# A change to a kernel

A Trainium2 kernel in raw Bass. Each change is traced through the code before it is run; then its result is given, and at the end why.

## The inputs

From the reference program:

~~~python
D_MODEL = 1024
BATCH = 1
SEQ = 256
DEPTH = 2
DEC_BATCH = 8
DEC_SEQ = 4
PAST_LEN = 256
PAGE_SIZE = 128
HEAD_DIM = 64
BLK = 128
ROPE_THETA = 10000.0
LN_EPS = 1e-5
RMS_EPS = 1e-6
TINY = 1e-30
ALPHA = (2 * DEPTH) ** 0.25
BETA = (8 * DEPTH) ** -0.25
N_EVEN = (DEPTH + 1) // 2
N_ODD = DEPTH // 2
HG_HEADS = 8
HG_DK = 64
HG_DV = 64
HG_CHUNK = 64
NSA_HEADS = 8
NSA_KV_HEADS = 2
NSA_GROUP = NSA_HEADS // NSA_KV_HEADS
CMP_BLOCK = 32
SEL_BLOCK = 64
SEL_RATIO = SEL_BLOCK // CMP_BLOCK
SEL_TOPN = 8
SEL_FORCE = 1e4
NSA_WINDOW = 512
EVEN_SPLITS = (HG_HEADS * HG_DK, HG_HEADS * HG_DK, HG_HEADS * HG_DV, HG_HEADS * HG_DV,
               NSA_HEADS * HEAD_DIM, 2 * NSA_KV_HEADS * HEAD_DIM, 2 * NSA_KV_HEADS * HEAD_DIM,
               2 * NSA_KV_HEADS * HEAD_DIM, 3 * NSA_HEADS)
EVEN_IN = sum(EVEN_SPLITS)
EVEN_MIX = HG_HEADS * HG_DV + NSA_HEADS * HEAD_DIM
DIL_HEADS = 16
DIL_CONFIGS = ((128, 1), (512, 4), (2048, 16))
DIL_MAX_WINDOW = 2048
PEER_HEADS = 8
~~~

The reference program's inputs, by name, type and shape:

~~~text
x_prompt: float32 [1, 256, 1024]
x_sample: float32 [8, 4, 1024]
state_hgrn: float32 [1, 8, 8, 64, 64]
cache_cmp_kv: float32 [1, 20, 128, 2, 2, 64]
cache_slc_kv: float32 [1, 20, 128, 2, 2, 64]
cache_win_kv: float32 [1, 8, 256, 2, 2, 64]
cache_dil_kv: float32 [1, 8, 256, 2, 16, 64]
page_table: int32 [8, 2]
hg_gamma: float32 [3, 512]
even_w_in: float32 [1, 1024, 3352]
even_w_out: float32 [1, 1024, 1024]
hg_norm_g: float32 [1, 512]
nsa_cmp_pe: float32 [1, 32, 2, 64]
odd_w_in: float32 [1, 1024, 3072]
odd_w_out: float32 [1, 1024, 1024]
ln_mix_g: float32 [2, 1024]
ln_mix_b: float32 [2, 1024]
peer_w_q: float32 [2, 1024, 2048]
peer_sub_keys: float32 [2, 8, 2, 128, 128]
peer_u: float32 [2, 16384, 1024]
peer_v: float32 [2, 16384, 1024]
ln_ffn_g: float32 [2, 1024]
ln_ffn_b: float32 [2, 1024]
~~~

## The kernel

This version passes the check below. Parts that the changes do not touch are left out, as marked.

~~~python
from contextlib import ExitStack
import numpy as np
import concourse.bass as bass
from concourse import mybir
F32 = mybir.dt.float32
U32 = mybir.dt.uint32
I32 = mybir.dt.int32
ALU = mybir.AluOpType
ACT = mybir.ActivationFunctionType
AX = mybir.AxisListType.X
D = 1024
KC = D // 128
SEQ = 256
DEC_B, DEC_T = 8, 4
NS = DEC_B * DEC_T
# ... lines 16 to 18 left out
NTOK = SEQ + NS
ROWS = (128, 128, NS)
TILES = len(ROWS)
DEPTH = 2
ALPHA = float((2 * DEPTH) ** 0.25)
LN_EPS, RMS_EPS, TINY = 1e-5, 1e-6, 1e-30
HD = 64
SCALE = HD ** -0.5
HG = 8
KV, GR = 2, 4
# ... lines 29 to 32 left out
HP = HEADS // 2
DIL = ((128, 1), (512, 4), (2048, 16))
PH, PK, NK = 8, 16, 128
EXPERTS = NK * NK
SLOTS = PH * PK
RING = 8
GROUP = 2
# ... lines 40 to 42 left out
def shape_constants():
    half = HD // 2
# ... lines 45 to 68 left out
    tok = p % NS
# ... lines 70 to 86 left out
    at, cols = {}, []
# ... lines 88 to 103 left out
class Core:
    def __init__(self, nc, ctx):
        self.nc, self.ctx, self.serial, self.stage_sems = nc, ctx, 0, []
# ... lines 107 to 110 left out
        self.xT = self.sbuf("xT", [128, KC, NTOK])
        self.const = self.sbuf("const", list(CONST.shape))
        self.ps = ctx.enter_context(nc.psum_tensor("ps", [128, 8, 512], F32))
# ... lines 114 to 141 left out
    def sbuf(self, name, shape, dt=F32, ctx=None):
        self.serial += 1
        return (ctx or self.ctx).enter_context(self.nc.sbuf_tensor(f"{name}_{self.serial}", shape, dt))
# ... lines 145 to 151 left out
    def bank(self, b):
        return self.ps[:, b, :]
# ... lines 154 to 159 left out
SMP = slice(0, NS)
def cols(t):
    return slice(COL0[t], COL0[t] + ROWS[t])
# ... lines 163 to 190 left out
def alone(k, *stages, scalar=None, following=()):
    with k.nc.Block() as block:
        @block.tensor
        def _(pe):
            for stage in stages:
                for _ in stage.run("tensor", pe):
                    pass
        @block.vector
        def _(dve):
            for stage in stages:
                for _ in stage.run("vector", dve):
                    pass
        @block.scalar
        def _(act):
            for stage in scalar or stages:
                for _ in stage.run("scalar", act):
                    pass
        @block.gpsimd
        def _(pool):
            for stage in stages:
                if "gpsimd" in stage.parts:
                    stage.parts["gpsimd"](pool)
        @block.sync
        def _(sp):
            for part in ("early loads", "sync"):
                for stage in stages:
                    if part in stage.parts:
                        stage.parts[part](sp)
            for stage in following:
                stage.parts.pop("early loads")(sp)
ALL_BANKS = tuple(range(8))
SIDE_BANKS = tuple(range(2, 8))
def transposes(k, name, groups, banks=ALL_BANKS, loads=(), early=False):
    nc, nb = k.nc, len(banks)
    turned, v_out, s_out, loaded = [k.sem(name, n) for n in ("turned", "v_out", "s_out", "loaded")]
    ident = k.c("ident")
    stage = Stage(k, len(groups) + 1, 1.5)
    sizes = [(srcs[0].shape[0], int(np.prod(srcs[0].shape[1:]))) for srcs, _ in groups]
    outs = ((v_out, nc.vector.tensor_copy), (s_out, nc.scalar.copy))
    def out_view(i):
        (rows, width), (srcs, dst) = sizes[i], groups[i]
        flat = k.bank(banks[i % nb])[0:width, 0:rows * len(srcs)]
        if len(dst.shape) == 3:
            return flat.rearrange("p (a b) -> p a b", b=dst.shape[2])
        return flat
    @stage.on("early loads" if early else "sync")
    def _(sp):
        for dst, src in loads:
            sp.dma_start(dst, src).then_inc(loaded, 16)
    @stage.on("tensor")
    def _(pe):
        if loads:
            pe.wait_ge(loaded, 16 * len(loads))
        for i, (srcs, dst) in enumerate(groups):
            rows, width = sizes[i]
            j = i - nb
            if j >= 0:
                pe.wait_ge((v_out, s_out)[j % 2], j // 2 + 1)
            for n, src in enumerate(srcs):
                last = nc.tensor.transpose(k.bank(banks[i % nb])[0:width, n * rows:(n + 1) * rows], src, ident[0:rows, 0:rows])
            last.then_inc(turned, 1)
            yield
        yield
    def take_out(eng, side):
        done, copy = outs[side]
        yield
        for i in range(len(groups)):
            if i % 2 == side:
                eng.wait_ge(turned, i + 1)
                copy(groups[i][1], out_view(i)).then_inc(done, 1)
            yield
    stage.on("vector")(lambda dve: take_out(dve, 0))
    stage.on("scalar")(lambda act: take_out(act, 1))
    return stage
def transpose_x(k, name, tiles=(0, 1, 2), banks=ALL_BANKS):
    groups = []
    for t in tiles:
        for c in range(0, KC, 4):
            groups.append(([k.x[0:ROWS[t], t, (c + j) * 128:(c + j + 1) * 128] for j in range(4)],
                           k.xT[:, c:c + 4, cols(t)]))
    return transposes(k, name, groups, banks)
def project_rows(k, name, w, widths, out, wbuf, tiles=(0, 1, 2), banks=ALL_BANKS):
    nc, nb, slots = k.nc, len(banks), wbuf.shape[1]
    starts = [sum(widths[:i]) for i in range(len(widths))]
    w_v = w.rearrange("(c p) n -> p c n", p=128)
    landed = [k.sem(name, f"w_landed{i}") for i in range(slots)]
    half_done, product, v_out, s_out = [k.sem(name, n) for n in ("half_done", "product", "v_out", "s_out")]
    n_t = len(tiles)
    loads = [(j, half) for j in range(len(widths)) for half in range(2)]
    jobs = [(j, t) for j in range(len(widths)) for t in tiles]
    ticks = []
    for j in range(len(widths)):
        for half in range(2):
            for t in tiles:
                ticks += [[("multiply", j, half, t, sub)] for sub in range(2)]
# ... lines 286 to 288 left out
    def load(sp, i):
        j, half = loads[i]
        sp.dma_start(wbuf[:, i % slots, :, 0:widths[j]], w_v[:, 4 * half:4 * half + 4, starts[j]:starts[j] + widths[j]])\
          .then_inc(landed[i % slots], 16)
    @stage.on("early loads")
    def _(sp):
        for i in range(slots):
            load(sp, i)
    @stage.on("sync")
    def _(sp):
        for i in range(slots, len(loads)):
            sp.wait_ge(half_done, n_t * (i - slots + 1))
            load(sp, i)
    @stage.on("tensor")
    def _(pe):
        for tick in ticks:
            for what, *rest in tick:
                if what == "multiply":
                    j, half, t, sub = rest
                    i, load = jobs.index((j, t)), 2 * j + half
                    if sub == 0:
                        pe.wait_ge(landed[load % slots], 16 * (load // slots + 1))
                        if half == 0 and i >= nb:
                            pe.wait_ge((v_out, s_out)[(i - nb) % 2], (i - nb) // 2 + 1)
                    for c in (2 * sub, 2 * sub + 1):
                        last = nc.tensor.matmul(k.bank(banks[i % nb])[0:ROWS[t], 0:widths[j]], k.xT[:, 4 * half + c, cols(t)],
                                                wbuf[:, load % slots, c, 0:widths[j]],
                                                start=(half == 0 and c == 0), stop=(half == 1 and c == 3))
# ... lines 317 to 319 left out
    def take_out(eng, side, done, copy):
        for tick in ticks:
            for what, *rest in tick:
                if what == "leave" and rest[0] % 2 == side:
                    i = rest[0]
                    j, t = jobs[i]
                    eng.wait_ge(half_done, 2 * n_t * j + n_t + i % n_t + 1)
                    copy(out(j, t), k.bank(banks[i % nb])[0:ROWS[t], 0:widths[j]]).then_inc(done, 1)
            yield
# ... lines 329 to 338 stand in the diff
    n_cols, n_by = n // 128, len(by)
    stage = Stage(k, 2 * n_cols + 1, 0.7 + n_tok / 256)
    def load(sp, j):
        sp.dma_start(wbuf[:, j % slots, :, :], w_v[:, :, 256 * j:256 * (j + 1)]).then_inc(landed[j % slots], 16)
    @stage.on("early loads")
    def _(sp):
        for j in range(slots):
            load(sp, j)
    @stage.on("sync")
    def _(sp):
        for j in range(slots, n // 256):
            sp.wait_ge(product, 2 * (j - slots + 1))
            load(sp, j)
    @stage.on("tensor")
    def _(pe):
        for i in range(n_cols):
            j = i // 2
            if i % 2 == 0:
# ... lines 357 to 366 stand in the diff
        yield
    def take_out(eng, side, done, copy):
        for _ in range(2):
            yield
# ... lines 371 to 377 stand in the diff
    copies = {"vector": nc.vector.tensor_copy, "scalar": nc.scalar.copy}
    for side, engine in enumerate(by):
        stage.on(engine)(lambda eng, side=side, engine=engine: take_out(eng, side, outs[side], copies[engine]))
    return stage
def norm_first(k, z, stats, variance):
    nc, step = k.nc, k.dve_steps
    for h in range(2):
        step(nc.vector.bn_stats(stats[:, 6 * h:6 * h + 6], z[:, 512 * h:512 * (h + 1)]))
    step(nc.vector.bn_aggr(stats[:, 12:14], stats[:, 0:12]))
# ... lines 387 to 395 left out
def project_out_and_norm(k, name, catT, w_piece, gain, bias, w, gb, z, stats, tiles=(0, 1, 2), banks=ALL_BANKS):
    nc, slots = k.nc, w.shape[1]
    landed = [k.sem(name, f"w_landed{i}") for i in range(slots)]
    row_landed, used, variance, rooted = [k.sem(name, n) for n in ("rows_landed", "w_used", "variance", "rooted")]
    n_t, pieces = len(tiles), KC // 2
# ... lines 401 to 403 left out
    by_tile = slots >= pieces
    order = [(i, n) for n in range(n_t) for i in range(pieces)] if by_tile else [(i, n) for i in range(pieces) for n in range(n_t)]
    def bank(n, h):
        return k.bank(banks[2 * n + h])
    def load(sp, i):
        for dst, src in w_piece(i, w[:, i % slots]):
            sp.dma_start(dst, src).then_inc(landed[i % slots], 16)
    @stage.on("early loads")
    def _(sp):
        for i in range(slots):
            load(sp, i)
    @stage.on("sync")
    def _(sp):
        sp.dma_start(gb[:, 0, :], gain.partition_broadcast(128)).then_inc(row_landed, 16)
        sp.dma_start(gb[:, 1, :], bias.partition_broadcast(128)).then_inc(row_landed, 16)
        for i in range(slots, pieces):
            sp.wait_ge(used, i - slots + 1)
            load(sp, i)
    @stage.on("tensor")
    def _(pe):
        for i, n in order:
            t = tiles[n]
            if n == 0:
                pe.wait_ge(landed[i % slots], 16 * sum(per[j] for j in range(i % slots, i + 1, slots)))
            for h in range(2):
                for c in range(2):
                    last = nc.tensor.matmul(bank(n, h)[0:ROWS[t], :], catT[:, 2 * i + c, cols(t)],
                                            w[:, i % slots, c, 512 * h:512 * (h + 1)],
# ... lines 432 to 435 left out
        for _ in range(3 * n_t):
            yield
    @stage.on("vector")
    def _(dve):
        for _ in range(pieces * n_t * 2):
            yield
        dve.wait_ge(row_landed, 32)
        for n, t in enumerate(tiles):
            dve.wait_ge(used, pieces * (n + 1) if by_tile else pieces)
            r = ROWS[t]
            b = banks[2 * n]
# ... lines 447 to 456 left out
    def _(act):
        for _ in range(pieces * n_t * 2):
            yield
        for n, t in enumerate(tiles):
# ... lines 461 to 465 left out
def rotate(k, src, dst, tile_rows, heads, tmp):
    nc, step = k.nc, k.dve_steps
    t, r = tile_rows
    half = HD // 2
# ... lines 470 to 472 left out
    a, b, c, e = [tmp[0:r, i, 0:heads * half].rearrange("p (h d) -> p h d", d=half) for i in range(4)]
    nc.vector.tensor_tensor(a, s[:, :, 0:half], cos, ALU.mult)
    nc.vector.tensor_tensor(b, s[:, :, half:HD], sin, ALU.mult)
    nc.vector.tensor_tensor(c, s[:, :, 0:half], sin, ALU.mult)
    step(nc.vector.tensor_tensor(e, s[:, :, half:HD], cos, ALU.mult))
    nc.vector.tensor_tensor(d[:, :, 0:half], a, b, ALU.subtract)
    step(nc.vector.tensor_tensor(d[:, :, half:HD], c, e, ALU.add))
def attention(k, name, items, bufs, pairs=(0, 2), turn_banks=(4, 5)):
# ... lines 481 to 486 left out
    rounds = [(i, j) for i, it in enumerate(items) for j in range(len(it["parts"]))]
    rounds_of = {i: [r for r, (ii, _) in enumerate(rounds) if ii == i] for i in range(n_items)}
    leaving = [i for i, it in enumerate(items) if it["leave"]]
# ... lines 490 to 501 left out
    for i in range(n_items):
        ticks.append([("normalise", i)])
        scores(i + 2)
        ticks.append([("turn", rounds_of[i][0]), ("copy", rounds_of[i][0])])
        mask_and_exp(i + 2)
        for r in rounds_of[i]:
            count = len(items[i]["parts"][rounds[r][1]][2])
            for at in range(0, count, 8):
                ticks.append([("values", r, at, min(at + 8, count))])
                if at == 0 and r != rounds_of[i][-1]:
                    ticks[-1] = [("turn", r + 1), ("copy", r + 1)] + ticks[-1]
# ... lines 513 to 529 left out
    def _(pe):
# ... lines 531 to 537 left out
        def turn(r):
# ... lines 539 to 544 left out
            for g in range(it["groups"]):
                last = nc.tensor.transpose(k.bank(turn_banks[r % n_tb])[0:kn, g * 128:g * 128 + it["rows"]],
                                           view(i)[:, g, k0:k0 + kn], k.c("ident")[0:it["rows"], 0:it["rows"]])
            last.then_inc(turned, 1)
        def values(r, a, b):
            i, j = rounds[r]
            k0, kn, mms = items[i]["parts"][j]
            if a == 0:
                pe.wait_ge(copied, r + 1)
                before = sum(1 for n in leaving if n < i)
                if j == 0 and before:
                    pe.wait_ge(left, before)
            for out, lhsT, pick, start, stop in mms[a:b]:
                last = nc.tensor.matmul(out, lhsT, pick(probT[0:kn, r % 2, :]), start=start, stop=stop, skip_group_check=True)
# ... lines 559 to 611 left out
    def _(act):
# ... lines 613 to 619 left out
        def copy(r):
            i, j = rounds[r]
            it = items[i]
            kn, w = it["parts"][j][1], (it["groups"] - 1) * 128 + it["rows"]
            act.wait_ge(turned, r + 1)
            if r >= 2:
                act.wait_ge(summed, r - 1)
            nc.scalar.copy(probT[0:kn, r % 2, 0:w], k.bank(turn_banks[r % n_tb])[0:kn, 0:w]).then_inc(copied, 1)
# ... lines 628 to 635 left out
def attention_buffers(k, name, width, turned, ctx, items=3):
    return (k.sbuf(name + "_prob", [128, items, width], ctx=ctx), k.sbuf(name + "_probT", [128, 2, turned], ctx=ctx),
            k.sbuf(name + "_small", [128, 4, 3, 4], ctx=ctx))
class StateInputs:
# ... lines 640 to 644 left out
    def load(self, k, sp, gamma, state):
# ... lines 646 to 649 left out
def recurrence(k, h, hT, cat, inputs, fin, new, norm_g, state_prompt, state_sample):
# ... lines 651 to 658 left out
    with ExitStack() as ctx:
# ... lines 660 to 670 left out
        with nc.Block() as block:
            @block.tensor
            def _(pe):
                pe.wait_ge(inputs.landed, 16 * inputs.loads)
                nc.tensor.transpose(k.bank(0)[:, 0:12], inputs.gamma[:, :], k.c("ident")[0:12, 0:12]).then_inc(s["gamma_turned"], 1)
# ... lines 676 to 706 left out
        with nc.Block() as block:
            @block.tensor
            def _(pe):
                for n in range(len(LEVELS) + 1):
                    for t in lanes(n):
                        if n:
                            pe.wait_ge(factors[t], n)
                        for hd in range(HG):
                            p = slice(64 * (hd % 2), 64 * (hd % 2) + 64)
                            dst = k.bank(2 * t + hd % 2)[0:ROWS[t], (hd // 2) * ROWS[t]:(hd // 2 + 1) * ROWS[t]]
                            last = nc.tensor.matmul(dst, key[p, hd // 2, cols(t)], pT[p, hd // 2, cols(t)], start=True, stop=True,
                                                    skip_group_check=True)
# ... lines 719 to 766 left out
        with nc.Block() as block:
# ... lines 768 to 783 left out
            def _(pe):
                mm = lambda *a, **b: nc.tensor.matmul(*a, skip_group_check=True, **b)
                for hd in range(HG):
# ... lines 787 to 790 left out
                    place = C4 * odd + c
# ... lines 792 to 902 left out
def sparse_attention(k, h, catT, caches, outs):
    nc, step = k.nc, k.dve_steps
    (cmp_p, cmp_s, slc_p, slc_s, win_p, win_s) = outs
    with ExitStack() as outer:
# ... lines 907 to 910 left out
        qT = {n: k.sbuf("q_T" + n, [128, GR, NTOK], ctx=outer) for n in ("nope", "rope")}
# ... lines 912 to 920 left out
        with nc.Block() as block:
# ... lines 922 to 929 left out
            def _(act):
                for t, r in enumerate(ROWS):
                    src = h[0:r, t, Q0:Q0 + 512].rearrange("p (kv g d) -> p g kv d", kv=KV, g=GR)
                    dst = qn[0:r, t, :].rearrange("p (g kv d) -> p g kv d", kv=KV, g=GR)
                    nc.scalar.copy(dst, src).then_inc(regrouped, 1)
# ... lines 935 to 988 left out
        for t in range(2):
            bank = 6 + t
# ... lines 991 to 1074 left out
def dilated_sample(k, name, q4, cache, qT, kT, val, catT, cached, ctx, banks, pairs, turn_banks, out_bank):
# ... lines 1076 to 1087 left out
    turn_keys = transposes(k, name + "_k", groups, banks, loads[0], True)
# ... lines 1089 to 1095 left out
    def _(dve):
        for c in range(2):
            last = nc.vector.tensor_tensor(q_b[:, c], bc(qT[:, 2 * q4 + c, SMP], 1, DEC_B), k.c("batch_cols"), ALU.mult)
# ... lines 1099 to 1102 left out
    out = lambda g: k.bank(out_bank)[64 * (g % 2):64 * (g % 2) + 64, NS * (g // 2):NS * (g // 2 + 1)]
    for g in range(4):
        p = slice(64 * (g % 2), 64 * (g % 2) + 64)
# ... lines 1106 to 1112 left out
        scores.append((NS * g, NS, PAST, NS, qT[p, hd // 2, SMP], kT[p, hd // 2, SMP], True, True))
# ... lines 1114 to 1116 left out
    item = dict(rows=128, groups=1, n=PAST + NS, mask=k.c("new_mask"), count=k.c("new_count"), gate=None, scores=scores, parts=parts,
                leave=[(catT[:, 2 * q4:2 * q4 + 2, SMP], k.bank(out_bank)[:, 0:2 * NS].rearrange("p (c q) -> p c q", q=NS))])
    return [turn_keys, spread, attention(k, name, [item], bufs, pairs, turn_banks)]
def turn_keys(k, name, sub_keys, keys, keysT, banks):
    return transposes(k, name, [([keys[:, 4 * i + j, :] for j in range(4)], keysT[:, 4 * i:4 * i + 4, :]) for i in range(4)],
                      banks, [(keys[:, :, :], sub_keys.rearrange("h c k d -> k (h c) d"))], True)
def route(k, name, layer, t, qT, keysT, slots, gate, xs, ctx, bank0, routed=None):
    nc, step = k.nc, k.dve_steps
    HC, r, v = 2 * PH, ROWS[t], k.nc.vector
# ... lines 1126 to 1129 left out
    top = k.sbuf(name + "_top", [128, PH, PK], ctx=ctx)
    sel = k.sbuf(name + "_sel", [128, PH, PK], U32, ctx)
    half = k.sbuf(name + "_half", [128, 2, PH, PK], U32, ctx)
    halff = k.sbuf(name + "_halff", [128, 2, PH, PK], ctx=ctx)
    ef = k.sbuf(name + "_ef", [128, 2, PH, PK], ctx=ctx)
    e = k.sbuf(name + "_e", [128, PH, PK], ctx=ctx)
    den = k.sbuf(name + "_den", [128, PH], ctx=ctx)
# ... lines 1137 to 1140 left out
    EXP_TICK = SCORE_TICKS + 2 + 3 * (HC // PIECE) + 2 + 3 * (PH // PIECE) + 10
# ... lines 1142 to 1144 left out
    def _(pe):
        for i in range(HC):
            last = nc.tensor.matmul(k.bank(bank0 + i // 4)[0:r, 128 * (i % 4):128 * (i % 4 + 1)], qT[:, i, cols(t)],
                                    keysT[:, i, :], start=True, stop=True, skip_group_check=True)
# ... lines 1149 to 1152 left out
        for _ in range(TICKS - SCORE_TICKS):
# ... lines 1154 to 1156 left out
        for _ in range(EXP_TICK):
# ... lines 1158 to 1160 left out
        for _ in range(TICKS - EXP_TICK):
            yield
    @stage.on("vector")
    def _(dve):
        count = 0
        for _ in range(SCORE_TICKS):
# ... lines 1167 to 1195 left out
        for _ in sixteen_best(s, val, at, HC):
# ... lines 1197 to 1199 left out
        for hd in range(PH):
# ... lines 1201 to 1206 left out
        for _ in sixteen_best(cand, top, sel, PH):
            count += 1
            yield
        v.tensor_scalar(half[0:r, 0], sel[0:r], 4, None, ALU.logical_shift_right)
        step(v.tensor_scalar(half[0:r, 1], sel[0:r], 15, None, ALU.bitwise_and))
        step(v.tensor_copy(halff[0:r], half[0:r]))
        for c in range(2):
            for op in (ALU.is_equal, ALU.mult):
                for hd in range(PH):
# ... lines 1216 to 1229 left out
        step(v.tensor_scalar(ef[0:r, 0], ef[0:r, 0], float(layer * EXPERTS), None, ALU.add))
        v.tensor_tensor(e[0:r], top[0:r], top[0:r, :, 0:1].broadcast_to([r, PH, PK]), ALU.subtract).then_inc(less, 1)
# ... lines 1232 to 1240 left out
        if t < 2:
            v.tensor_copy(slots, ef[:, 0].rearrange("p h k -> p (h k)"))
            last = v.tensor_copy(gate, e[:].rearrange("p h k -> p (h k)"))
        else:
            for q in range(4):
                some = slice(NS * q, NS * (q + 1))
                v.tensor_copy(slots[some, 0:NS], ef[0:r, 0].rearrange("p h k -> p (h k)")[:, some])
                v.tensor_copy(xs[some, :], k.x[0:NS, 2, :])
                last = v.tensor_copy(gate[some, 0:NS], e[0:r].rearrange("p h k -> p (h k)")[:, some])
        step(last)
        if routed is not None:
            v.memset(k.pad[:, :], 0.0).then_inc(routed, 1)
        while count < TICKS:
# ... lines 1254 to 1273 stand in the diff
        self.k, self.table, self.slots, self.gate, self.xs, self.outs = k, table, slots, gate, xs, outs
        self.gain, self.bias = gain, bias
        self.uv = k.sbuf("uv", [128, RING, 2 * D], ctx=ctx)
        self.dot, self.gelu, self.wgt = [k.sbuf(n, [128, 2, GROUP], ctx=ctx) for n in ("dot", "gelu", "wgt")]
        self.diag = k.sbuf("diag", [128, RING, 128], ctx=ctx)
        self.acc = k.sbuf("acc", [128, D], ctx=ctx)
        self.gb = k.sbuf("ffn_gb", [128, DEPTH, 2, D], ctx=ctx)
        self.z = k.sbuf("ffn_z", [128, D], ctx=ctx)
        self.stats = k.sbuf("ffn_stats", [128, 16], ctx=ctx)
        self.landed = [k.sem(f"row_landed{i}") for i in range(RING)]
        (self.dotted, self.gelued, self.weighed, self.spread, self.used, self.variance, self.rooted, self.rows_in, self.sum_read,
         self.normed, self.routed, self.added, self.folded) = [k.sem(n) for n in (
             "dotted", "gelued", "weighed", "spread", "row_used", "ffn_variance", "ffn_rooted", "ffn_rows_in", "sum_read", "normed",
             "routed", "row_added", "shares_folded")]
        self.n = FIRST[-1]
        self.ticks = self.n + LAG + 3
    def visit(self, s):
        return max(i for i in range(len(VISITS)) if FIRST[i] <= s)
    def at(self, s):
        i = self.visit(s)
        return VISITS[i][1], s - FIRST[i]
# ... lines 1295 to 1297 left out
    def count(self, dve, s):
        return sum(1 for i in range(s + 1) if self.by_dve(i) == dve)
    def shared(self, i):
        return any(self.by_dve(s) for s in range(FIRST[i], FIRST[i + 1]))
    def folds(self, i):
        return sum(1 for n in range(i + 1) if self.shared(n))
    def wait_used(self, eng, s):
        eng.wait_ge(self.added if self.by_dve(s) else self.used, self.count(self.by_dve(s), s))
    def pool(self, pool):
        for s in range(self.n):
# ... lines 1308 to 1313 left out
            self.k.nc.gpsimd.indirect_dma_start(
                out=self.uv[:, s % RING, :], out_offset=None, in_=self.table,
                in_offset=bass.IndirectOffsetOnAxis(ap=self.slots[:, t, j:j + 1], axis=0)).then_inc(self.landed[s % RING], 16)
    def vector(self, dve):
        k, nc = self.k, self.k.nc
        dve.wait_ge(self.rows_in, 16 * 2 * DEPTH)
        def ending(s):
            return next((i for i in range(len(VISITS)) if FIRST[i + 1] - 1 + LAG == s), None)
        for s in range(self.ticks):
            if s < self.n:
# ... lines 1324 to 1329 left out
                ins = nc.vector.tensor_tensor_reduce(self.uv[:, s % RING, 0:D], self.uv[:, s % RING, 0:D], x, 1.0, 0.0, ALU.mult, ALU.add,
# ... lines 1331 to 1342 left out
            if 0 <= q < self.n and self.by_dve(q):
                grp, i, done = q // GROUP, self.visit(q), self.count(True, q) - 1
                w, v = self.wgt[:, grp % 2, q % GROUP:q % GROUP + 1], self.uv[:, q % RING, D:2 * D]
                dve.wait_ge(self.weighed, grp + 1)
                if done:
                    dve.wait_ge(self.added, done)
                if not any(self.by_dve(other) for other in range(FIRST[i], q)):
# ... lines 1350 to 1352 left out
            for later in range(3):
                i = ending(s - later)
                if i is None:
                    continue
                layer, t = VISITS[i]
# ... lines 1358 to 1371 left out
                else:
                    norm_third(k, z, k.x[0:r, t, :], self.gb[0:r, layer, 0, :], self.gb[0:r, layer, 1, :])
                    nc.vector.memset(k.pad[:, :], 0.0).then_inc(self.normed, 1)
            yield
    def scalar(self, act):
        k, nc = self.k, self.k.nc
        for s in range(self.ticks):
# ... lines 1379 to 1384 left out
            if s % GROUP == 0 and 0 < s <= self.n:
                grp = s // GROUP - 1
                act.wait_ge(self.weighed, grp + 1)
                for g in range(GROUP):
                    step = s - GROUP + g
                    if self.by_dve(step):
                        continue
# ... lines 1392 to 1398 left out
            i = next((i for i in range(len(VISITS)) if FIRST[i + 1] - 1 + LAG == s), None)
            if i is not None:
                r = ROWS[VISITS[i][1]]
# ... lines 1402 to 1404 left out
    def tensor(self, pe):
        k, nc = self.k, self.k.nc
        for tick in range(self.ticks):
            s = tick - LAG
            if 0 <= s < self.n:
# ... lines 1410 to 1416 left out
                if not self.by_dve(s):
                    for c in range(2):
                        last = nc.tensor.matmul(k.bank(c)[0:m, :], self.diag[:, s % RING, 0:m],
                                                self.uv[:, s % RING, D + 512 * c:D + 512 * (c + 1)],
                                                start=(j == 0), stop=(j == STEPS[i] - 1 and not self.shared(i)), skip_group_check=True)
                    last.then_inc(self.used, 1)
                if j == STEPS[i] - 1 and self.shared(i):
                    pe.wait_ge(self.added, self.count(True, s))
                    for c in range(2):
                        last = nc.tensor.matmul(k.bank(c)[0:m, :], k.c("ident" if t < 2 else "fold")[:, 0:m],
                                                self.acc[:, 512 * c:512 * (c + 1)], start=False, stop=True, skip_group_check=True)
                    last.then_inc(self.folded, 1)
            yield
    def loads(self, sp):
        for layer in range(DEPTH):
            sp.dma_start(self.gb[:, layer, 0, :], self.gain[layer].partition_broadcast(128)).then_inc(self.rows_in, 16)
# ... lines 1433 to 1441 stand in the diff
def side_ticks(k, stages, name, eng, ended, base):
    for n, stage in enumerate([Stage(k, 0)] + stages):
        yield from stage.run(name, eng)
        eng.drain().then_inc(ended, 1)
        yield
        eng.wait_ge(ended, 4 * (base + n + 1))
        yield
def experts_and_side_work(k, experts, windows):
    ended = k.sem("side_stage_ended")
    spans = []
    for i in range(len(windows)):
        spans.append((windows[i][0], windows[i + 1][0] if i + 1 < len(windows) else experts.ticks))
    def both(name, eng):
        main = {"tensor": experts.tensor, "vector": experts.vector, "scalar": experts.scalar}[name](eng)
        base = 0
        for (a, b), (_, stages) in zip(spans, windows):
# ... lines 1458 to 1461 left out
            done = 0
            for n in range(b - a):
                next(main)
                while done < len(weights) and (n == b - a - 1 or reached[done] * (b - a) <= reached[-1] * (n + 1)):
                    next(side)
                    done += 1
            for _ in side:
                raise AssertionError("side work left over")
        for _ in main:
            raise AssertionError("steps left over")
    with k.nc.Block() as block:
        @block.gpsimd
        def _(pool):
            experts.pool(pool)
# ... lines 1476 to 1485 left out
        def _(sp):
            experts.loads(sp)
            n = 0
            for _, stages in windows:
                if not stages:
                    continue
                chain = [Stage(k, 0)] + stages
                for stage, following in zip(chain, stages + [None]):
                    if "sync" in stage.parts:
                        stage.parts["sync"](sp)
                    if following and "early loads" in following.parts:
                        following.parts["early loads"](sp)
# ... lines 1498 to 1502 left out
            experts.stores(sp)
def dilated_tile(k, name, t, a, o, val, kT):
    r, tiles = ROWS[t], (t,)
    stages = [transpose_x(k, name + "_x", tiles, SIDE_BANKS)]
    with ExitStack() as outer:
        catT = k.xT
        qT = k.sbuf(name + "_qT", [128, HP, COL0[t] + r], ctx=outer)
        cached = k.sbuf(name + "_cache", [128, 2, DEC_B, NPG, 256], ctx=outer) if t == 2 else None
        with ExitStack() as inner:
            qk = k.sbuf(name + "_qk", [128, 1, 2 * D], ctx=inner)
            with ExitStack() as load:
                if t == 2:
                    wbuf = cached[:, :].rearrange("p x b n (c z) -> p (x b n c) z", z=256)\
                        .rearrange("p (s c n) z -> p s c (n z)", s=4, c=4)
                else:
                    wbuf = k.sbuf(name + "_w", [128, 3, 4, 512], ctx=load)
                out = lambda j, _: qk[0:r, 0, 512 * j:512 * (j + 1)] if j < 4 else val[0:r, t, 512 * (j - 4):512 * (j - 3)]
                stages.append(project_rows(k, name + "_in", a["odd_w_in"][0], [512] * 6, out, wbuf, tiles, SIDE_BANKS))
# ... lines 1521 to 1523 left out
            groups = [([qk[0:r, 0, at + 128 * (c + j):at + 128 * (c + j + 1)] for j in range(4)], dst[:, c:c + 4, cols(t)])
                      for dst, at in ((qT, 0), (kT, D)) for c in range(0, HP, 4)]
            stages.append(transposes(k, name + "_qk", groups, SIDE_BANKS))
# ... lines 1527 to 1530 left out
        if t == 2:
            for q4 in range(HEADS // 4):
                with ExitStack() as inner:
                    stages += dilated_sample(k, f"{name}_s{q4}", q4, a["cache_dil_kv"], qT, kT, val, catT, cached, inner, SIDE_BANKS,
                                             (2, 4), (6,), 7)
        else:
            with ExitStack() as inner:
                bufs = attention_buffers(k, f"{name}_p{t}", 512 * (t + 1), 512, inner)
                stages.append(dilated_prompt(k, f"{name}_p{t}", t, qT, kT, val, catT, bufs, (2, 4), (6,), 7))
# ... lines 1540 to 1542 left out
        stages.append(project_out_and_norm(k, name + "_out", catT, lambda i, dst: [(dst, w_v[:, 2 * i:2 * i + 2, :])], a["ln_mix_g"][1],
                                           a["ln_mix_b"][1], w, gb, z, stats, tiles, SIDE_BANKS))
    stages.append(transpose_x(k, name + "_y", tiles, SIDE_BANKS))
    return stages
def late_routing(k, name, t, a, route_tile):
    with ExitStack() as late:
        qT = k.sbuf(name + "_qT", [128, 2 * PH, COL0[t] + ROWS[t]], ctx=late)
        keysT = k.sbuf(name + "_keysT", [128, 2 * PH, NK], ctx=late)
        with ExitStack() as load:
# ... lines 1552 to 1558 stand in the diff
    with ExitStack() as ctx:
        h = k.sbuf("h", [128, TILES, EVEN_ROWS], ctx=ctx)
        w_in = a["even_w_in"][0]
        widths = [512, 512, 512, 512, 280]
        caches = SparseCaches(k, ctx)
        fin = k.sbuf("hg_fin", [128, HG // 2, HD], ctx=ctx)
        new = k.sbuf("hg_new", [128, HG // 2, DEC_B, HD], ctx=ctx)
        with ExitStack() as hg:
            cat = k.sbuf("cat", [128, TILES, 512], ctx=hg)
            hT = k.sbuf("hT", [128, 8, NTOK], ctx=hg)
            state_inputs = StateInputs(k, hg)
            with ExitStack() as load:
                wbuf = k.sbuf("even_w", [128, 4, 4, 512], ctx=load)
                wbuf_T = k.sbuf("even_wT", [128, 3, 8, 256], ctx=load)
                out = lambda j, t: h[0:ROWS[t], t, 512 * j:512 * j + widths[j]]
                rows = project_rows(k, "even", w_in[:, 1024:], widths, out, wbuf)
                columns = project_cols(k, "even_T", w_in, 1024, hT, wbuf_T)
                alone(k, transpose_x(k, "x0"), following=(rows,))
                alone(k, caches.stage(k, state_inputs, a), rows, following=(columns,))
                alone(k, columns)
            recurrence(k, h, hT, cat, state_inputs, fin, new, a["hg_norm_g"][0], o["state_prompt"], o["state_sample"])
            alone(k, transposes(k, "cat", [([cat[0:r, t, 128 * c:128 * (c + 1)] for c in range(4)], k.xT[:, 0:4, cols(t)])
                                           for t, r in enumerate(ROWS)]))
        sparse_attention(k, h, k.xT, caches, [o[n] for n in ("cmp_p", "cmp_s", "slc_p", "slc_s", "win_p", "win_s")])
def build(nc, a, o):
    with ExitStack() as whole:
# ... lines 1585 to 1590 left out
        with ExitStack() as ctx:
            slots = k.sbuf("slots", [128, TILES, SLOTS], U32, ctx)
            gate = k.sbuf("gate", [128, TILES, SLOTS], ctx=ctx)
            xs = k.sbuf("xs", [128, D], ctx=ctx)
            experts = Experts(k, a["experts"], slots, gate, xs, a["ln_ffn_g"], a["ln_ffn_b"], (o["y_prompt"], o["y_sample"]), ctx)
            r = lambda layer, t, qT, keysT, inner, routed=experts.routed: route(
                k, f"route{layer}{t}", layer, t, qT, keysT, slots[:, t], gate[:, t], xs, inner, 0 if routed is None else 2, routed)
            w_out = a["even_w_out"][0]
            def even_piece(i, dst):
                if i < 2:
                    return [(dst, w_out[256 * i:256 * (i + 1)].rearrange("(c p) n -> p c n", p=128))]
                return [(dst[64 * kv:64 * kv + 64], w_out[512 + 256 * kv + 128 * (i - 2):512 + 256 * kv + 128 * (i - 1)]
                         .rearrange("(g d) n -> d g n", d=HD)) for kv in range(KV)]
            with ExitStack() as first:
                qT = k.sbuf("peer_qT", [128, 2 * PH, NTOK], ctx=first)
                keysT = k.sbuf("peer_keysT", [128, 2 * PH, NK], ctx=first)
                wbuf = experts.uv[:, :, :].rearrange("p s (c n) -> p s c n", n=256)
# ... lines 1608 to 1638 stand in the diff
            k.side = False
            experts_and_side_work(k, experts, [(start, work[name]) for name, start, _ in WINDOWS])
_OUTS = [("y_prompt", (1, SEQ, D)), ("y_sample", (DEC_B, DEC_T, D)), ("state_prompt", (1, 1, HG, 64, 64)),
         ("state_sample", (1, DEC_B, HG, 64, 64))]
for _n in ("cmp", "slc", "win"):
    _OUTS += [(_n + "_p", (1, 1, SEQ, 2, KV, HD)), (_n + "_s", (1, DEC_B, DEC_T, 2, KV, HD))]
_OUTS += [("dil_p", (1, 1, SEQ, 2, HEADS, HD)), ("dil_s", (1, DEC_B, DEC_T, 2, HEADS, HD))]
def kernel(**inputs):
    import numpy as _np
# ... lines 1648 to 1653 left out
    given["experts"] = _np.concatenate([u, v], axis=2).reshape(DEPTH * EXPERTS, 2 * D)
# ... lines 1655 to 1661 left out
~~~

## The check

Each version is built for the chip and then run in the instruction-level simulator with its race detector on. The run must end, and the outputs must be finite and agree with the reference within bounds. A version can fail by a data race, a semaphore race, a deadlock, NaN or inf, wrong values, a read of memory that it has not written, or a refusal by the build. The simulator fills memory that was never written with NaN and refuses most reads of bytes that still belong to an earlier tile. The race detector takes semaphore waits and drains, with what follows from them, as order. Queue order serves between TensorE's matmuls and transposes, except in the row-tile case below; on another engine it does not order a compute instruction's write after an earlier compute instruction's read, whatever the distance. It also counts as data races, when nothing orders them, two engines on one PSUM bank and 32-partition quadrant, reads included; two matmuls from different row tiles of one tiling mode into one bank and quadrant; and two Pool instructions in which different Q7 cores both read or both write the same 16 partitions, the cores being counted from each operand's start partition. A wait on an engine's compute instruction covers its earlier compute instructions. Most reads of SBUF or PSUM bytes last written under another tensor's name are refused, padding included.

## Change 1, to the kernel above

~~~diff
--- before.py
+++ after.py
@@ -329,10 +329,12 @@
     stage.on("vector")(lambda dve: take_out(dve, 0, v_out, nc.vector.tensor_copy))
     stage.on("scalar")(lambda act: take_out(act, 1, s_out, nc.scalar.copy))
     return stage
-def project_cols(k, name, w, n, outT, wbuf, tok=slice(0, NTOK), banks=ALL_BANKS, by=("vector", "scalar")):
+def project_cols(k, name, w, n, outT, wbuf, toks=(slice(0, NTOK),), banks=ALL_BANKS, by=("vector", "scalar")):
     nc, nb, slots = k.nc, len(banks), wbuf.shape[1]
     w_v = w.rearrange("(c p) n -> p c n", p=128)
-    n_tok = tok.stop - tok.start
+    sizes = [tok.stop - tok.start for tok in toks]
+    places = [slice(sum(sizes[:i]), sum(sizes[:i + 1])) for i in range(len(toks))]
+    n_tok = sum(sizes)
     landed = [k.sem(name, f"w_landed{i}") for i in range(slots)]
     product = k.sem(name, "product")
     outs = [k.sem(name, {"vector": "v_out", "scalar": "s_out"}[engine]) for engine in by]
@@ -357,10 +359,13 @@
                 pe.wait_ge(landed[j % slots], 16 * (j // slots + 1))
             if i >= nb:
                 pe.wait_ge(outs[(i - nb) % n_by], (i - nb) // n_by + 1)
-            for c in range(KC):
-                last = nc.tensor.matmul(k.bank(banks[i % nb])[:, 0:n_tok], wbuf[:, j % slots, c, 128 * (i % 2):128 * (i % 2 + 1)],
-                                        k.xT[:, c, tok], start=(c == 0), stop=(c == KC - 1))
-                if c == KC // 2 - 1:
+            for half in range(2):
+                for tok, place in zip(toks, places):
+                    for c in range(KC // 2 * half, KC // 2 * (half + 1)):
+                        last = nc.tensor.matmul(k.bank(banks[i % nb])[:, place], wbuf[:, j % slots, c, 128 * (i % 2):128 * (i % 2 + 1)],
+                                                k.xT[:, c, tok], start=(c == 0 and place.start == 0),
+                                                stop=(c == KC - 1 and place.stop == n_tok), skip_group_check=True)
+                if half == 0:
                     yield
             last.then_inc(product, 1)
             yield
@@ -371,7 +376,9 @@
         for i in range(n_cols):
             if i % n_by == side:
                 eng.wait_ge(product, i + 1)
-                copy(outT[:, i, tok], k.bank(banks[i % nb])[:, 0:n_tok]).then_inc(done, 1)
+                for tok, place in zip(toks, places):
+                    last = copy(outT[:, i, tok], k.bank(banks[i % nb])[:, place])
+                last.then_inc(done, 1)
             yield
             if i < n_cols - 1:
                 yield
@@ -1254,20 +1261,20 @@
             count += 1
             yield
     return stage
-ORDER = (2, 0, 1)
-VISITS = [(layer, t) for layer in range(DEPTH) for t in ORDER]
+VISITS = ((0, 0), (0, 2), (0, 1), (1, 0), (1, 1), (1, 2))
 STEPS = [SLOTS // 4 if t == 2 else SLOTS for _, t in VISITS]
 FIRST = [sum(STEPS[:i]) for i in range(len(STEPS) + 1)]
 WINDOWS = (
-    ("route 0 0", FIRST[0], ()),
-    ("route 0 1", FIRST[1], ()),
-    ("mixer 2", FIRST[1] + 30, (3,)),
-    ("route 1 2", FIRST[2] + 16, ()),
-    ("mixer 0", FIRST[2] + 46, (3,)),
-    ("route 1 0", FIRST[3] - 16, ()),
-    ("mixer 1", FIRST[3] + 16, (3,)),
-    ("route 1 1", FIRST[5] - 34, ()),
-    ("nothing", FIRST[5], (3,)),
+    ("route 0 2", FIRST[0], ()),
+    ("route 0 1", FIRST[0] + 60, ()),
+    ("mixer 0", FIRST[1] + 6, (3,)),
+    ("route 1 0", FIRST[3] - 50, ()),
+    ("nothing", FIRST[3] - 10, (3,)),
+    ("mixer 1", FIRST[3] + 6, (3,)),
+    ("route 1 1", FIRST[4] - 44, ()),
+    ("mixer 2", FIRST[4] - 8, (3,)),
+    ("route 1 2", FIRST[5] - 46, ()),
+    ("nothing", FIRST[5] - 10, (3,)),
 )
 class Experts:
     def __init__(self, k, table, slots, gate, xs, gain, bias, outs, ctx):
@@ -1433,9 +1440,10 @@
             sp.dma_start(self.gb[:, layer, 1, :], self.bias[layer].partition_broadcast(128)).then_inc(self.rows_in, 16)
     def stores(self, sp):
         y_prompt, y_sample = self.outs
-        for i in range(len(ORDER)):
-            t = ORDER[i]
-            sp.wait_ge(self.normed, len(ORDER) + i + 1)
+        for i, (layer, t) in enumerate(VISITS):
+            if layer < DEPTH - 1:
+                continue
+            sp.wait_ge(self.normed, i + 1)
             dst = y_prompt[0, 128 * t:128 * (t + 1), :] if t < 2 else y_sample.rearrange("b t d -> (b t) d")
             self.k.store(sp, dst, self.k.x[0:ROWS[t], t, :])
         self.k.wait_for_stores(sp)
@@ -1552,7 +1560,7 @@
             wbuf = k.sbuf(name + "_w", [128, 3, 8, 256], ctx=load)
             keys = k.sbuf(name + "_keys", [128, 2 * PH, 128], ctx=load) if t == 2 else qT[:, :, 0:128]
             stages = [turn_keys(k, name + "_keys", a["peer_sub_keys"][1], keys, keysT, SIDE_BANKS),
-                      project_cols(k, name + "_q", a["peer_w_q"][1], 2 * PH * 128, qT, wbuf, cols(t), SIDE_BANKS)]
+                      project_cols(k, name + "_q", a["peer_w_q"][1], 2 * PH * 128, qT, wbuf, (cols(t),), SIDE_BANKS)]
         with ExitStack() as inner:
             return stages, [route_tile(1, t, qT, keysT, inner)]
 def first_mixer(k, a, o):
@@ -1608,31 +1616,27 @@
                 with ExitStack() as load:
                     keys = k.sbuf("peer_keys", [128, 2 * PH, 128], ctx=load)
                     turn = turn_keys(k, "peer_keys", a["peer_sub_keys"][0], keys, keysT, (6, 7))
-                    qs = k.sbuf("peer_qs", [NS, 2 * PH * 128], ctx=load)
-                    sample_queries = project_rows(k, "peer_qs", a["peer_w_q"][0], [512] * 4, lambda j, _: qs[:, 512 * j:512 * (j + 1)],
-                                                  experts.uv[:, :, :].rearrange("p s (c n) -> p s c n", n=512), (2,), (0, 1, 2, 3, 4, 5))
+                    queries = project_cols(k, "peer_q0", a["peer_w_q"][0], 2 * PH * 128, qT, wbuf, (cols(0),), (0, 1, 2, 3, 4, 5))
                     with ExitStack() as mix:
                         w = k.sbuf("even_w_out", [128, 4, 2, D], ctx=mix)
                         gb, z, stats = experts.gb[:, 0], experts.z, experts.stats
                         alone(k, project_out_and_norm(k, "even_out", k.xT, even_piece, a["ln_mix_g"][0], a["ln_mix_b"][0], w, gb, z, stats),
-                              following=(turn, sample_queries))
+                              following=(turn, queries))
                     alone(k, transpose_x(k, "x1"))
-                    alone(k, turn, sample_queries)
-                    alone(k, transposes(k, "peer_qs_T", [([qs[:, 128 * (4 * i + j):128 * (4 * i + j + 1)] for j in range(4)],
-                                                          qT[:, 4 * i:4 * i + 4, SMP]) for i in range(4)]))
+                    alone(k, turn, queries)
                 with ExitStack() as load:
-                    sample, prompt = r(0, 2, qT, keysT, load, None), project_cols(
-                        k, "peer_qp", a["peer_w_q"][0], 2 * PH * 128, qT, wbuf, slice(NS, NTOK), (4, 5, 6, 7), ("scalar",))
-                    alone(k, sample, prompt, scalar=(prompt, sample))
+                    first_route, rest = r(0, 0, qT, keysT, load, None), project_cols(
+                        k, "peer_q12", a["peer_w_q"][0], 2 * PH * 128, qT, wbuf, (SMP, cols(1)), (4, 5, 6, 7), ("scalar",))
+                    alone(k, first_route, rest, scalar=(rest, first_route))
                 k.side = True
                 work = {"nothing": []}
-                for t in range(2):
+                for t in (2, 1):
                     with ExitStack() as inner:
                         work[f"route 0 {t}"] = [r(0, t, qT, keysT, inner)]
             with ExitStack() as second:
                 val = k.sbuf("dil_val", [128, TILES, D], ctx=second)
                 kT = k.sbuf("dil_kT", [128, HP, NTOK], ctx=second)
-                for t, name in zip(ORDER, ("sample", "first", "last")):
+                for t, name in ((0, "first"), (1, "last"), (2, "sample")):
                     work[f"mixer {t}"] = dilated_tile(k, name, t, a, o, val, kT)
                     late, work[f"route 1 {t}"] = late_routing(k, name, t, a, r)
                     work[f"mixer {t}"] += late
~~~

### Trace

**1. Hunks.**
- `project_cols` takes `toks`, a tuple of token slices, packed side by side in one PSUM bank by `places`.
- Its matmul loop becomes half, then slice, then chunk, with `start`/`stop` tied to the first and last place.
- Its take-out makes one copy per slice and one increment per bank.
- `VISITS` becomes (0,0),(0,2),(0,1),(1,0),(1,1),(1,2); `WINDOWS` is re-cut; `ORDER` goes.
- `stores` enumerates `VISITS`.
- `late_routing` passes `(cols(t),)`.
- `build` projects tile 0 queries first and routes tile 0 alone beside a projection of `(SMP, cols(1))`. `qs` and its transposes go. Side routes run 2, then 1; mixers run 0, 1, 2.

**2. Do two slices in one bank break accumulation?** For `(SMP, cols(1))` sizes are 32 and 128, so places are 0:32 and 32:160, and n_tok is 160, under 512. Half 0, slice 0, c=0 has `start=True`. The Trainium skill (PSUM) states that this clears the bits of the whole 2 KiB bank over the quadrants written, here all four. Slice 1, c=0 has start False, finds bits clear in columns 32:160 and overwrites; c=1..3 add. Half 1 adds c=4..7 to both. No second `start` lands in the open bank, and the columns are disjoint. `stop` falls on c=7 of place 32:160. With one slice the flags equal the old ones. The group closes correctly, and `skip_group_check=True` covers the interleaving.

**3. Ticks and bank reuse.** Each i still yields once after half 0 and once after the increment: 2·16 plus the last yield, as `Stage(k, 2 * n_cols + 1, ...)` counts. With banks (4,5,6,7) and `by=("scalar",)`, i=4 waits `s_out` ≥ 1 and i=15 waits 12. The increment is on the second copy, and a wait on it covers the first copy too. The reader waits `product` ≥ i+1, which follows the last matmul of both slices.

**4. Who writes qT before each read?** COL0 follows from `SMP = slice(0, NS)` and the old `slice(NS, NTOK)` for the prompt: cols(0)=32:160, cols(1)=160:288. `queries` fills 32:160 in the block before `first_route` reads it. `rest` writes 0:32 and 160:288, disjoint from that read. Routes 0 2 and 0 1 come in the later block. All of `k.xT` is ready after `transpose_x(k, "x1")`.

**5. Weights.** `wbuf` is uv viewed as [128, 8, 8, 256], so 8 slots for 2048/256 = 8 pieces; the reload loop `range(8, 8)` is empty. `queries` loads early, during the out projection, when uv is idle. `rest` loads in a later block, after the matmuls that read the first contents. Its semaphores carry another name. The landed wait is 16 for every piece.

**6. Banks in the two lone blocks.** `turn` uses 6 and 7, `queries` 0 to 5. Then route has bank0 = 0 and `bank0 + i // 4` reaches 3, while `rest` uses 4 to 7. There is no sharing. Scalar runs `rest` before the route's part; TensorE issues the route's scores first, then `rest`, so neither waits on the other in a ring. The vector engine has only the route's work, as `by` names scalar alone.

**7. Tick numbers.** STEPS are 128, 32, 128, 128, 128, 32; FIRST is 0, 128, 160, 288, 416, 544, 576. Windows: route 0 2 at 0–60, route 0 1 at 60–134, mixer 0 at 134–238, route 1 0 at 238–278, nothing at 278–294, mixer 1 at 294–372, route 1 1 at 372–408, mixer 2 at 408–498, route 1 2 at 498–534, then nothing. Routes finish before visits at 128, 160, 288, 416 and 544. The order of `routed` increments equals the visit order 1 to 5; the pool's wait lines are left out, but a count by visit index still matches.

**8. Does a mixer read x before the norm writes it?** The norm of visit 0 runs on DVE at s = 127+LAG to 129+LAG, from `ending(s - later)`. Mixer 0 begins at 134 after `next(main)` of that tick, so LAG up to 5 is safe; the same sum holds for mixer 1 (289+LAG against 294). LAG is in a left-out line. Matmuls at `tick - LAG` follow a group of two by a few ticks, so a small LAG is plausible. Given the order, the empty first stage's `drain().then_inc(ended, 1)` and wait order DVE's norm before TensorE's transposes. Tile 2's norm ends just after 160, far before 408.

**9. xs, slots, gate.** Route 0 2 writes `xs` by tick 60; visit 1 reads it from 128 to 160; route 1 2 rewrites it after 498. Drains of many stages lie between, so DVE's write after its read is ordered. slots[:,0] and gate[:,0] are rewritten at 238–278, after visit 0; slots[:,1] at 372–408, after visit 2.

**10. Attention dependencies and lifetime.** Tile 1's prompt attention needs tile 0's kT and val: mixer 0 precedes mixer 1. Tile 2 reads `kT[p, hd // 2, SMP]` and its cache. The `first` buffers are last used by route 0 1, which ends before mixer 0, whose buffers may overlay them; the opening drain stage of mixer 0 separates them.

**11. DVE shares.** Sharing begins at 134. Whichever modulus is behind `(3,)`, FIRST values are multiples of 32, so step j=0 is not the shared residue and `start=(j == 0)` is issued. Sample visits use `"fold"`, already provided for. `folds` counts generically.

**12. A "nothing" window in the middle.** The sync loop says `if not stages: continue`, and n does not advance there. On the compute engines, whether `base` advances for an empty list is in left-out lines 1458–1461. If it did, `wait_ge(ended, 4 * (base + n + 1))` could never be met by mixer 1. Nothing printed shows that it does; the point stays open.

**13. Stores.** Layer 1 visits have i = 3, 4, 5, so waits 4, 5, 6 on `normed`; tiles 0, 1, 2 match the visit order. No printed use of `ORDER` remains.

**14. Weighing.** No printed line yields a fault. Two unseen points remain: LAG against the +6 starts, and `base` over the middle empty window, which would deadlock. The riskiest new access is the second slice's accumulation into a bank opened by the first, closed by `start=(c == 0 and place.start == 0)`. The forecast is a pass.

Verdict before the run: it passes the check (chance of passing: 77 in 100).

### Result

The version passed the check. It also gave the right result on a Trainium2 chip.

## Why change 1 passed

A near version failed with a data race:

~~~text
PsumBankConflict: PSUM bank conflict (core 0): PE WRITE(ps) and the earlier DVE READ(ps) both use PSUM bank 6, partitions 0-31, and nothing orders them: the earlier instruction is DVE instruction #409 and engine PE is only synchronized with DVE instructions through #408.
Prior Instruction I-2909 : DVE TensorCopy wait:S[peer_keys_turned_162]>=3 out=[dt.float32@peer_keysT_160_set+1024:[[2048, 128], [1, 512]]] in=[dt.float32@ps_set+3072:[[4096, 128], [1, 512]]]  update:S[peer_keys_v_out_163]++1
[cut]
~~~

From that version to this one:

~~~diff
--- before.py
+++ after.py
@@ -1617,5 +1617,5 @@
                     keys = k.sbuf("peer_keys", [128, 2 * PH, 128], ctx=load)
                     turn = turn_keys(k, "peer_keys", a["peer_sub_keys"][0], keys, keysT, (6, 7))
-                    queries = project_cols(k, "peer_q0", a["peer_w_q"][0], 2 * PH * 128, qT, wbuf, (cols(0),))
+                    queries = project_cols(k, "peer_q0", a["peer_w_q"][0], 2 * PH * 128, qT, wbuf, (cols(0),), (0, 1, 2, 3, 4, 5))
                     with ExitStack() as mix:
                         w = k.sbuf("even_w_out", [128, 4, 2, D], ctx=mix)
~~~

The place that breaks most easily is the block `alone(k, turn, queries)`, where two stages with separate semaphores share PSUM. `turn` gets `(6, 7)`: its four groups go to banks 6, 7, 6, 7, and the vector engine copies out groups 0 and 2. TensorE waits only for copies whose bank it reuses within `turn`, so nothing there waits for the copy of group 2.

`queries` now names `(0, 1, 2, 3, 4, 5)`, so it never enters banks 6 and 7. Its own reuse begins at i=6, guarded by `if i >= nb:` and `outs[(i - nb) % n_by]`.

The near version left out that argument, so `banks=ALL_BANKS` gave nb=8. Column block i=6 then wrote bank 6 with no wait for any copy, since 6 < 8; it waited only for its weights. The message fits: the vector copy waits `peer_keys_turned` >= 3, which is group 2; it reads ps+3072, which is 6·512; and TensorE is synchronized only through the preceding vector instruction. The PE writer's own line is cut, so the i=6 matmul is the likely partner.

The rule, that two engines on one bank and quadrant need an order, reads included, is in the message and the Trainium skill's PSUM page, which calls it a hardware error. The near version on a chip: not run.

The trace in hindsight. The forecast was right. Step 6 decided it: "`turn` uses 6 and 7, `queries` 0 to 5" is the separation that the near version lacks, though it does not say that TensorE never waits for the last copies of `turn`. Step 14 ranked the two-slice accumulation as riskier; step 2 closes that properly. One clause is false: step 11's "Whichever modulus is behind `(3,)`" claims too much, since with a modulus of 5 the start 288, which lies in a `(3,)` window, leaves residue 3; the argument holds for 4, 8, 16 or 32. Step 8 (LAG), step 11 (the residue behind `(3,)`) and step 12 (`base` over an empty middle window) rested on left-out lines. The pass settles step 12's hang for this version and, for the order the simulator checks, the +6 starts of step 8; it does not show the value of LAG.

To carry over. When a stage is put into a block beside another one, compare their PSUM bank lists, default arguments included: a stage has no reuse wait for its first use of a bank, so its reuse waits need not order that use after the other stage's last copies out of a shared bank.
